# A change to a kernel

A Trainium2 kernel in Tile for eight cores. Each change is traced through the code before it is run; then its result is given, and at the end why.

## The inputs

From the reference program:

~~~python
D_MODEL = 1024
BATCH = 1
SEQ = 1024
DEPTH = 1
N_ATTN_HEADS = 4
ATTN_HEAD_DIM = 64
ATTN_V_DIM = 2 * ATTN_HEAD_DIM
ATTN_QK_WIDTH = N_ATTN_HEADS * 2 * ATTN_HEAD_DIM
ATTN_WIDTH = N_ATTN_HEADS * ATTN_V_DIM
ROPE_THETA = 10000.0
Q_BLOCK = 128
CONV_WIDTH = 512
CONV_SIZE = 3
PEER_HEADS = 8
PEER_N_KEYS = 128
PEER_N_EXPERTS = PEER_N_KEYS * PEER_N_KEYS
PEER_HALF_DIM = 128
PEER_TOPK = 16
TOKEN_CHUNK = 128
NORM_EPS = 1e-6
IN_SIZES = (ATTN_QK_WIDTH, ATTN_QK_WIDTH, ATTN_WIDTH, CONV_WIDTH, CONV_WIDTH, CONV_WIDTH, D_MODEL, D_MODEL)
IN_WIDTH = 2 * ATTN_QK_WIDTH + ATTN_WIDTH + 3 * CONV_WIDTH + 2 * D_MODEL
kernel_name = "hybrid_diffattn_shortconv_peer_block"
_drawn_inputs = setup_float32
def setup_float32(seed: int = 0) -> dict:
    key = jax.random.key(0)
    ks = jax.random.split(key, 20)
    f32 = jnp.float32
    n = lambda k, shape, sc: jax.random.normal(k, shape, f32) * sc
    return {
        "x": n(ks[0], (BATCH, SEQ, D_MODEL), 1.0),
        "attn_norm_w": 1.0 + n(ks[1], (DEPTH, D_MODEL), 0.01),
        "w_in": n(ks[2], (DEPTH, D_MODEL, IN_WIDTH), D_MODEL ** -0.5),
        "lambda_q1": n(ks[3], (DEPTH, ATTN_HEAD_DIM), 0.1),
        "lambda_k1": n(ks[4], (DEPTH, ATTN_HEAD_DIM), 0.1),
        "lambda_q2": n(ks[5], (DEPTH, ATTN_HEAD_DIM), 0.1),
        "lambda_k2": n(ks[6], (DEPTH, ATTN_HEAD_DIM), 0.1),
        "subln_w": 1.0 + n(ks[7], (DEPTH, ATTN_V_DIM), 0.01),
        "conv_w": n(ks[8], (DEPTH, CONV_SIZE, CONV_WIDTH), CONV_SIZE ** -0.5),
        "w_proj_attn": n(ks[9], (DEPTH, ATTN_WIDTH, D_MODEL), ATTN_WIDTH ** -0.5),
        "w_proj_conv": n(ks[10], (DEPTH, CONV_WIDTH, D_MODEL), CONV_WIDTH ** -0.5),
        "w_out": n(ks[11], (DEPTH, D_MODEL, D_MODEL), D_MODEL ** -0.5),
        "ffn_norm_w": 1.0 + n(ks[12], (DEPTH, D_MODEL), 0.01),
        "w_query": n(ks[13], (DEPTH, D_MODEL, PEER_HEADS * 2 * PEER_HALF_DIM), D_MODEL ** -0.5),
        "sub_keys": n(ks[14], (DEPTH, PEER_HEADS, 2, PEER_N_KEYS, PEER_HALF_DIM), PEER_HALF_DIM ** -0.5),
        "expert_u": n(ks[15], (DEPTH, PEER_N_EXPERTS, D_MODEL), D_MODEL ** -0.5),
        "expert_v": n(ks[16], (DEPTH, PEER_N_EXPERTS, D_MODEL), PEER_HEADS ** -0.5),
        "final_norm_w": 1.0 + n(ks[17], (D_MODEL,), 0.01),
    }
def setup_float32(seed=0):
    import zlib
    import numpy as np
    out = dict(_drawn_inputs(seed))
    spreads = {}
    factors = {'attn_norm_w': 2.833,
     'lambda_q1': 12.741,
     'lambda_q2': 64.0,
     'subln_w': 40.488,
     'ffn_norm_w': 28.192,
     'final_norm_w': 33.034,
     'lambda_k1': 3.14}
    for name, (base, spread) in spreads.items():
        noise = np.random.default_rng([zlib.crc32(name.encode()), seed]).standard_normal(out[name].shape)
        drawn = base * np.exp(spread * noise) if base else spread * noise
        out[name] = __import__('jax').numpy.asarray(drawn.astype(out[name].dtype))
    for name, factor in factors.items():
        out[name] = (out[name] * factor).astype(out[name].dtype)
    return out
def setup_inputs():
    return {k: jnp.asarray(v).astype(jnp.bfloat16) for k, v in setup_float32(0).items()}
~~~

## The kernel

This version passes the check below. Parts that the changes do not touch are left out, as marked.

~~~python
import ml_dtypes
import numpy as np
import concourse.bass as bass
from concourse import mybir
BF = mybir.dt.bfloat16
F16 = mybir.dt.float16
F32 = mybir.dt.float32
FR = mybir.dt.float32r
U32 = mybir.dt.uint32
ALU = mybir.AluOpType
ACTF = mybir.ActivationFunctionType
AX = mybir.AxisListType
GRP = [list(range(8))]
# ... lines 14 to 16 left out
def _tables():
# ... lines 18 to 29 left out
    iota16 = np.repeat(np.arange(128, dtype=np.float32)[:, None], 16, 1).reshape(-1)
    iotar = np.repeat(np.arange(16, dtype=np.float32), 128)
    return c2, s2, perm, ident, iota16, iotar
def kernel(tc, ins, outs):
# ... lines 34 to 40 left out
    d_small = nc.inline_tensor(np.broadcast_to(np.concatenate([iota16_np, iotar_np])[None], (128, 4096)).astype(ml_dtypes.bfloat16), name="tabiota")
    pid = nc.sync.partition_id()
    pida = nc.scalar.partition_id()
    persist = tc.alloc_tile_pool(name="persist", bufs=1, side="left")
    uT = persist.tile([128, 8, 2048], BF, name="uT")
    keysT = persist.tile([128, 16, 128], BF, name="keysT")
# ... lines 47 to 49 left out
    idf = persist.tile([128, 128], F32, name="idf")
    idh = persist.tile([128, 128], F16, name="idh")
# ... lines 52 to 60 left out
    post = tc.alloc_tile_pool(name="post", bufs=1, side="left")
# ... lines 62 to 68 left out
    def pst(nm, tag, shape=(128, 512), dt=F32):
        return ps.tile(list(shape), dt, name=nm, tag=tag, bufs={"s": 3, "pj": 2, "st": 2, "mr": 1}[tag])
    def HS(hf):
        return slice(hf * 512, (hf + 1) * 512)
# ... lines 73 to 125 left out
        for R in range(8):
# ... lines 127 to 150 left out
        for hf in range(2):
            nc.tensor.matmul(ssp[hf][:], lhsT=ones[:], rhs=PTb[:, k, HS(hf)], start=first, stop=last)
    def qkmm(k):
        for hf in range(2):
# ... lines 155 to 174 left out
    tg = [t1("tg") for g in range(2)]
# ... lines 176 to 208 left out
        for hf in range(2):
# ... lines 210 to 212 left out
        for hf in range(2):
            yield from job_conv(hf)
        yield from job_proj(640, 768, 1, done_g(1))
        for hf in range(2):
# ... lines 217 to 220 left out
        for _ in range(n):
# ... lines 222 to 254 left out
    with tc.manual_schedule(engines=ALLE):
        def send(k, dst, src, pat, **kw):
            n0 = cc.remote_dma_broadcast_einops(dst, src, remote_sem=cc.sems[k], rearrange=pat, **kw)
            cc.wait_inc(cc.sems[k], n0, acquire=[dst])
# ... lines 259 to 263 left out
        for hf in range(2):
# ... lines 265 to 303 left out
        for hf in range(2):
# ... lines 305 to 307 left out
        for hf in range(2):
# ... lines 309 to 337 left out
        for hf in range(2):
# ... lines 339 to 389 left out
        coll = tc.collective(replica_groups=GRP, shared_outs=[O[:], cvr[:], thr[:]], sems=4, stream="o")
        cc = coll.__enter__()
# ... lines 392 to 419 left out
        nc.vector.tensor_tensor(out=at16[:], in0=dif[:], in1=small[:, 16:20].unsqueeze(2).to_broadcast([128, 4, 128]), op=ALU.mult)
        nc.scalar.preload_act_table_set("natural_log_exp_and_others")
        send_th(0)
        coll.__exit__(None, None, None)
        attn.release()
        wvp = tc.alloc_tile_pool(name="wvp", bufs=1, side="right", reuse_waits="tile")
# ... lines 426 to 434 stand in the diff
            qs = slice(q8 * 256, q8 * 256 + 256)
            dq = nc.sync.dma_start(out=wqs[q8][:], in_=ins["w_query"][0].rearrange("(k p) n -> p k n", p=128)[:, :, qs])
            tc.add_manual_dep(dq.ins, a_.ins.name, mybir.DependencyInfo(mybir.DependencyClass.Sync, mybir.DependencyReason.DATA))
        coll = tc.collective(replica_groups=GRP, shared_outs=[hnT[:]], sems=1)
        cc = coll.__enter__()
        mg = post.tile([128, 8, 128], F16, name="mg")
        def ycv(hf):
            ycp = pst("ycp", "s")
# ... lines 443 to 476 left out
        hfw = post.tile([128, 1024], F16, name="hfw", tag="mh", bufs=2)
        dgr = post.tile([128, 128], F16, name="dgr")
        for a, c0, c1 in ((0, 0, 512), (1, 512, 768), (2, 768, 1024)):
            nc.vector.scalar_tensor_tensor(out=h_sb[:, c0:c1], in0=hps[c0 // 512][:, c0 % 512:c0 % 512 + c1 - c0], scalar=8.0, in1=x_own[:, c0:c1], op0=ALU.mult, op1=ALU.add)
            nc.scalar.activation(junk[:, 0:c1 - c0], h_sb[:, c0:c1], ACTF.Square, scale=1.0 / 32, accum_out=small[:, 25 + a:26 + a])
        nc.vector.tensor_scalar(out=small[:, 23:24], in0=small[:, 25:26], scalar1=small[:, 26:27], scalar2=1e-6, op0=ALU.add, op1=ALU.add)
        for hf in range(2):
            nc.vector.tensor_tensor(out=hfw[:, HS(hf)], in0=h_sb[:, HS(hf)], in1=fwr[:, HS(hf)], op=ALU.mult)
        nc.scalar.activation(small[:, 24:25], small[:, 27:28], ACTF.Ln, bias=small[:, 23:24], scale=1.0)
        nc.scalar.activation(small[:, 22:23], small[:, 24:25], ACTF.Exp, scale=-0.5)
# ... lines 487 to 492 stand in the diff
            hnps.append(hnp)
            for k in range(4):
                nc.tensor.matmul(hnp[:, k * 128:(k + 1) * 128], lhsT=hfw[:, (hf * 4 + k) * 128:(hf * 4 + k + 1) * 128], rhs=dgr[:], start=True, stop=True)
        for hf in range(2):
# ... lines 497 to 514 stand in the diff
        nc.vector.memset(iotar[0:1, 0:1, 0:1, 0:1], 0.0)
        n0 = cc.remote_dma_broadcast_einops(hnT[:], hnTd[:], remote_sem=cc.sems[0], repeat="R p k t -> S p R k t")
        cc.wait_inc(cc.sems[0], n0, acquire=[hnT[:]])
        coll.__exit__(None, None, None)
    inp.release()
    wts.release()
# ... lines 521 to 527 stand in the diff
    qTp = gat.tile([128, 16, 128], F16, name="qTp")
    sps = [psS.tile([128, 4, 128], F32, name="sps%d" % q) for q in range(4)]
    s1 = gat.tile([128, 16, 128], F32, name="s1")
    vv = gat.tile([128, 16, 16], F32, name="vv")
    ix = gat.tile([128, 16, 16], U32, name="ix")
    def top16(q4):
        hs = range(q4 * 4, q4 * 4 + 4)
        for i in hs:
            nc.vector.max(out=vv[:, i, 0:8], in_=sps[q4][:, i % 4, :])
        for i in hs:
            nc.vector.match_replace(out=s1[:, i, :], in_to_replace=vv[:, i, 0:8], in_values=sps[q4][:, i % 4, :], imm_value=-3.0e38)
        for i in hs:
            nc.vector.max_index(out=ix[:, i, 0:8], in_max=vv[:, i, 0:8], in_values=sps[q4][:, i % 4, :])
        for i in hs:
            nc.vector.max(out=vv[:, i, 8:16], in_=s1[:, i, :])
        for i in hs:
            nc.vector.max_index(out=ix[:, i, 8:16], in_max=vv[:, i, 8:16], in_values=s1[:, i, :])
    def ublock(a, mids={}):
        ups = [psU.tile([128, 512], F32, name="up", tag="o%d" % hf, bufs=2) for hf in range(2)]
        for hf in range(2):
# ... lines 548 to 563 stand in the diff
                hpi = q4 * 4 + m
                for k in range(8):
                    nc.tensor.matmul(qp[:, m * 128:(m + 1) * 128], lhsT=wqs[hpi // 2][:, k, (hpi % 2) * 128:(hpi % 2 + 1) * 128], rhs=hnTs[:, k, :], start=(k == 0), stop=(k == 7))
# ... lines 567 to 575 stand in the diff
            nc.sync.dma_start_transpose(out=uT[:, k, 1024:2048], in_=ins["expert_u"][0][bass.ds(pid * 2048 + 1024, 1024), k * 128:(k + 1) * 128])
# ... lines 577 to 603 stand in the diff
        for a in range(1, 7):
# ... lines 605 to 642 stand in the diff
        nc.vector.tensor_tensor(out=ent[:, 2].rearrange("p k h -> p h k"), in0=ex2[:], in1=gs[:, 8:16].unsqueeze(2).to_broadcast([128, 8, 16]), op=ALU.mult)
        entT = ffn.tile([128, 3, 128], BF, name="entT")
        psS.release()
        psG = tc.alloc_tile_pool(name="psG", bufs=1, space=bass.MemoryType.PSUM, reuse_waits="tile")
        ep = psG.tile([128, 512], F32, name="ep", tag="g", bufs=2)
        ep2 = psG.tile([128, 512], F32, name="ep", tag="g", bufs=2)
        def ept():
            for w in range(2):
                nc.tensor.transpose(ep[:, w * 128:(w + 1) * 128], ent[:, w].rearrange("p k h -> p (k h)"), idf[:])
            nc.vector.tensor_copy(entT[:, 0:2].rearrange("p a b -> p (a b)"), ep[:, 0:256])
# ... lines 653 to 730 stand in the diff
                    pend.append(b)
                elif i % 8 == 1:
                    flush()
        def vzero():
            for hf in range(2):
                nc.tensor.matmul(accV[hf][:], lhsT=zz[:], rhs=V[0][:, 0, HS(hf)], start=True, stop=False, skip_group_check=True)
        def vquad(q):
            flush()
            for hf in range(2):
# ... lines 740 to 746 stand in the diff
            acs[0] = gp_.tile([128, 2, 512], FR, name="acs", tag="oa", bufs=2)
            nc.scalar.copy(acs[0][:, 0], accV[0][:])
            nc.vector.tensor_copy(acs[0][:, 1], accV[1][:])
        def vsum_b():
            for hf in range(2):
                yp = psG.tile([128, 512], F32, name="yp", tag="g", bufs=2)
                nc.tensor.matmul(yp[96:128, :], lhsT=sel32[:], rhs=acs[0][:, hf], start=True, stop=True)
                yps.append(yp)
        def vsum_c():
            nc.scalar.copy(y_sb[96:128, 0:512], yps[0][96:128, :])
            nc.vector.tensor_copy(y_sb[96:128, 512:1024], yps[1][96:128, :])
        Av = A[:].rearrange("p a (r t) -> p a r t", r=8)
        Ws = {}
# ... lines 760 to 770 stand in the diff
            for a in range(alo, ahi):
# ... lines 772 to 778 stand in the diff
            with tc.collective(replica_groups=GRP, shared_outs=[ysl], shared_ins=[src], sems=1, stream="p") as cc:
# ... lines 780 to 799 stand in the diff
            nc.vector.tensor_tensor(out=h2[q, cs], in0=y_sb[q, cs], in1=h_sb[q, cs], op=ALU.add)
        def hsq(lo, hi, c0, c1, a):
            q, cs = slice(lo, hi), slice(c0, c1)
            nc.scalar.activation(jk[q, cs], h2[q, cs], ACTF.Square, scale=1.0 / 32, accum_out=small[q, 28 + a:29 + a])
        def norm(lo, hi, c0, c1, a):
            hadd(lo, hi, c0, c1)
            hsq(lo, hi, c0, c1, a)
        def rstd(q, a, bias):
            nc.scalar.activation(small[q, 31:32], small[q, 28 + a:29 + a], ACTF.Ln, bias=bias, scale=1.0)
            nc.scalar.activation(small[q, 32:33], small[q, 31:32], ACTF.Exp, scale=-0.5)
        def scale(lo, hi):
            rstd(slice(lo, hi), 0, eps[lo:hi])
            scl(lo, hi)
        def scl(lo, hi):
            q = slice(lo, hi)
            nc.vector.scalar_tensor_tensor(out=fo[q], in0=h2[q], scalar=small[q, 32:33], in1=fnr[q], op0=ALU.mult, op1=ALU.mult)
        def gather(lo, hi, st="f"):
            p = slice(lo, hi)
            with tc.collective(replica_groups=GRP, shared_outs=[fa[p]], sems=1, stream=st) as cc:
                n0 = cc.remote_dma_broadcast_einops(fa[p], fo[p], remote_sem=cc.sems[0], repeat="R p n -> S p R n")
                cc.wait_inc(cc.sems[0], n0, acquire=[fa[p]])
            nc.sync.dma_start(out=outv[p], in_=fa[p])
        def final(lo, hi):
            norm(lo, hi, 0, 1024, 0)
            scale(lo, hi)
            gather(lo, hi)
# ... lines 826 to 850 stand in the diff
        udot(2)
        gstep(2)
        wmul(0, (2,))
        ublock(15)
        free.extend(range(8, 16))
        gstep(4)
        wmul(0, (3,))
        udot(2)
# ... lines 859 to 876 stand in the diff
                if j == 4 and b == 0:
                    gsend(5)
                    reduce_(3, pte, 0, 1024)
                    gather(0, 32)
                gstep((3, 2, 3, 2)[b])
                if b == 0 and 1 <= j < 4:
                    gsend(j + 1)
                if b == 1 and 1 <= j < 4:
                    reduce_(j - 1, pte, 0, 1024)
                udot(DOT[j][b])
                if b == 2:
                    wmul(j + 1)
                if j == 3 and b == 0:
                    nc.scalar.preload_act_table_set("natural_log_exp_and_others")
                if j == 3 and b == 2:
                    norm(0, 32, 0, 1024, 0)
                    scale(0, 32)
                if j == 4 and b == 1:
                    gstep(64)
                if j == 4 and b == 3:
                    norm(32, 64, 0, 1024, 0)
                    rstd(slice(32, 64), 0, eps[32:64])
        reduce_(4, evac(4), 0, 1024)
        vquad(7)
# ... lines 901 to 935 stand in the diff
        def fmul(c0, c1):
            nc.vector.tensor_tensor(out=h2f[q, c0:c1], in0=h2[q, c0:c1], in1=fnr[q, c0:c1], op=ALU.mult)
        hadd(64, 80, 0, 1024)
# ... lines 939 to 944 stand in the diff
        gat2(3, 64, 80)
        piece(2, opl, 896, 1024)
        psum(0, 512, 0)
        fmul(0, 512)
        psum(512, 896, 1)
        psum(896, 1024, 2)
        nc.vector.tensor_scalar(out=small[q, 33:34], in0=small[q, 28:29], scalar1=small[q, 29:30], scalar2=1e-6, op0=ALU.add, op1=ALU.add)
        fmul(512, 1024)
        rstd(q, 2, small[q, 33:34])
        nc.vector.tensor_scalar(out=fo[q], in0=h2f[q], scalar1=small[q, 32:33], scalar2=None, op0=ALU.mult)
# ... lines 955 to 962 left out
~~~

## The check

Each version is built for the chip and then run in the instruction-level simulator with its race detector on. The run must end, and the outputs must be finite and agree with the reference within bounds. A version can fail by a data race, a semaphore race, a deadlock, NaN or inf, wrong values, a read of memory that it has not written, or a refusal by the build. The simulator fills memory that was never written with NaN and refuses most reads of bytes that still belong to an earlier tile. Tile gives a tile its slot at its first write; tiles of one tag take their slots in the order in which the code first writes them, while other ready work may be reordered; a deadlock over slots is found when the kernel is built.

## Change 1, to the kernel above

~~~diff
--- before.py
+++ after.py
@@ -426,9 +426,14 @@
         wqs = [wvp.tile([128, 8, 256], BF, name="wqs", tag="wv%d" % p) for p in range(8)]
         iota16 = wvp.tile([128, 128, 16], BF, name="iota16")
         iotar = wvp.tile([128, 16, 16, 8], BF, name="iotar")
-        hnT = wvp.tile([128, 8, 8, 96], F16, name="hnT", tag="hnT")
-        hnTd = wvp.tile([128, 8, 96], F16, name="hnTd")
+        hnT = wvp.tile([128, 8, 8, 88], F16, name="hnT", tag="hnT")
+        hnTd = wvp.tile([128, 8, 88], F16, name="hnTd")
         hrep = wvp.tile([128, 1024], F16, name="hrep")
+        hrepB = wvp.tile([128, 1024], F16, name="hrepB")
+        maskB = wvp.tile([128, 32], BF, name="maskB")
+        maskk = wvp.tile([128, 16], F32, name="maskk")
+        selR = wvp.tile([128, 16, 8], BF, name="selR")
+        sel32b = wvp.tile([128, 32], BF, name="sel32b")
         mask4 = wvp.tile([128, 32], BF, name="mask4")
         sel32 = wvp.tile([128, 32], FR, name="sel32")
         for q8, a_ in enumerate((af["o"], af["cv"], af_th1, af_th0, af_th0, af_th0, af_th0, af_th0)):
@@ -487,6 +492,8 @@
         nc.vector.tensor_scalar(out=dgr[:], in0=idh[:], scalar1=small[:, 22:23], scalar2=None, op0=ALU.mult)
         dg4 = post.tile([128, 4, 32], F16, name="dg4")
         nc.vector.tensor_copy(dg4[:], dgr[:, 96:128].unsqueeze(1).to_broadcast([128, 4, 32]))
+        dgB = post.tile([128, 16, 8], F16, name="dgB")
+        nc.vector.tensor_copy(dgB[:], dgr[:, 88:96].unsqueeze(1).to_broadcast([128, 16, 8]))
         hnps, hrps = [], []
         for hf in range(2):
             hnp = pst("hnp", "s")
@@ -497,18 +504,29 @@
             hrp = pst("hrp", "st")
             hrps.append(hrp)
             nc.tensor.matmul(hrp[:], lhsT=dg4[:].rearrange("p g t -> p (g t)"), rhs=hfw[:, HS(hf)], start=True, stop=True)
+        hrb = pst("hrb", "pj")
+        nc.tensor.matmul(hrb[:], lhsT=dgB[:].rearrange("p g t -> p (g t)"), rhs=hfw[:, HS(0)], start=True, stop=True)
         for hf in range(2):
             hv = hnps[hf][:].rearrange("p (k t) -> p k t", k=4)
             if hf == 0:
                 nc.scalar.copy(hnTs[:, 0:2, :], hv[:, 0:2, :])
                 nc.scalar.copy(hnTs[:, 2:4, :], hv[:, 2:4, :])
-                nc.scalar.copy(hnTd[:, 0:4, :], hv[:, :, 0:96])
+                nc.scalar.copy(hnTd[:, 0:4, :], hv[:, :, 0:88])
             else:
                 nc.vector.tensor_copy(hnTs[:, 4:8, :], hv)
-                nc.vector.tensor_copy(hnTd[:, 4:8, :], hv[:, :, 0:96])
+                nc.vector.tensor_copy(hnTd[:, 4:8, :], hv[:, :, 0:88])
         for hf in range(2):
             nc.vector.tensor_copy(hrep[:, HS(hf)], hrps[hf][:])
+        nc.scalar.copy(hrepB[:, HS(0)], hrb[:])
+        hrb = pst("hrb", "pj")
+        nc.tensor.matmul(hrb[:], lhsT=dgB[:].rearrange("p g t -> p (g t)"), rhs=hfw[:, HS(1)], start=True, stop=True)
+        nc.scalar.copy(hrepB[:, HS(1)], hrb[:])
+        nc.vector.memset(maskB[:], 0.0)
+        nc.vector.tensor_copy(selR[:], idh[:, 88:96].unsqueeze(1).to_broadcast([128, 16, 8]))
         with nc.allow_low_precision(reason="zeros and ones"):
+            nc.vector.reduce_sum(maskB[:, 24:32], idh[:].rearrange("p (g t) -> p t g", t=8), axis=AX.X)
+            nc.vector.reduce_sum(maskk[:], idh[:].rearrange("p (g t) -> p g t", t=8), axis=AX.X)
+            nc.vector.reduce_sum(sel32b[:], idf[:].rearrange("p (c t) -> p t c", c=4), axis=AX.X)
             nc.vector.reduce_sum(mask4[:], idh[:].rearrange("p (g t) -> p t g", g=4), axis=AX.X)
             nc.vector.reduce_sum(sel32[:], idf[:].rearrange("p (c t) -> p t c", c=4), axis=AX.X)
         nc.vector.memset(iota16[0:1, 0:1, 0:1], 0.0)
@@ -521,7 +539,32 @@
     post.release()
     ps.release()
     ffn = tc.alloc_tile_pool(name="ffn", bufs=1, side="left", reuse_waits="tile")
-    A = ffn.tile([128, 16, 768], BF, name="A")
+    A = ffn.tile([128, 16, 704], BF, name="A")
+    gix = ffn.tile([128, 40], U32, name="gix")
+    ggt = ffn.tile([128, 40], F32, name="ggt")
+    lo4 = slice(96, 128)
+    LENT = [("h2", 2, 1), ("h2f", 1, 1), ("jk", 1, 1), ("fo", 1, 1), ("y_sb", 1, 1), ("pt", 1, 2), ("pt", 1, 2)]
+    GB = {8 * c + k: uT[:, k, c * 1024:(c + 1) * 1024] for c in range(2) for k in range(8)}
+    for tg, n, nb in LENT:
+        ge = ffn.tile([128, n, 1024], BF, name="ge", tag=tg, bufs=nb)
+        for i in range(n):
+            GB[len(GB) + 4] = ge[:, i]
+    free = list(range(20, 28))
+    closed = []
+    slot = {}
+    nxt = {"u": 0, "v": 0}
+    U8 = [[("u", 8 * k + i) for i in range(8)] for k in range(5)]
+    V8 = [[("v", 8 * k + i) for i in range(8)] for k in range(5)]
+    seq = U8[0] + U8[1] + U8[2] + V8[0] + U8[3] + V8[1] + U8[4] + V8[2] + V8[3] + V8[4]
+    def gstep(n):
+        for _ in range(n):
+            if seq and free:
+                kind, i = seq.pop(0)
+                c = slot[kind, i] = free.pop(0)
+                nc.gpsimd.indirect_dma_start(out=GB[c], out_offset=None, in_=ins["expert_" + kind][0],
+                                             in_offset=bass.IndirectOffsetOnAxis(ap=gix[:, i:i + 1], axis=0))
+    def give(cs):
+        free.extend(c for c in cs if c < (20 if closed else 25))
     psU = tc.alloc_tile_pool(name="psU", bufs=1, space=bass.MemoryType.PSUM, reuse_waits="tile")
     psS = tc.alloc_tile_pool(name="psS", bufs=1, space=bass.MemoryType.PSUM, reuse_waits="tile")
     gat = tc.alloc_tile_pool(name="gat", bufs=1, side="left", reuse_waits="tile")
@@ -548,16 +591,73 @@
             for k in range(8):
                 if (hf, k) in mids:
                     mids[hf, k]()
-                nc.tensor.matmul(ups[hf][:, 0:384], lhsT=uT[:, k, a * 128:(a + 1) * 128], rhs=hnT[:, hf * 4:hf * 4 + 4, k, :],
+                nc.tensor.matmul(ups[hf][:, 0:352], lhsT=uT[:, k, a * 128:(a + 1) * 128], rhs=hnT[:, hf * 4:hf * 4 + 4, k, :],
                                  start=(k == 0), stop=(k == 7))
-            nc.scalar.activation(A[:, a, hf * 384:(hf + 1) * 384], ups[hf][:, 0:384], ACTF.Gelu)
+            nc.scalar.activation(A[:, a, hf * 352:(hf + 1) * 352], ups[hf][:, 0:352], ACTF.Gelu)
             if (hf, 8) in mids:
                 mids[hf, 8]()
+    cand = gat.tile([128, 8, 5, 16], F32, name="cand")
+    candf = cand[:].rearrange("p h a b -> p h (a b)")
+    cand2 = gat.tile([128, 8, 80], F32, name="cand2")
+    top = gat.tile([128, 8, 16], F32, name="top")
+    pos = gat.tile([128, 8, 16], U32, name="pos")
+    ent = gat.tile([128, 3, 16, 8], F32, name="ent")
+    rr = gat.tile([128, 2, 8, 16], U32, name="rr")
+    bt = gat.tile([128, 4, 8, 16], U32, name="bt")
+    rf = gat.tile([128, 2, 2, 16, 4], BF, name="rf")
+    ixf = gat.tile([128, 2, 2, 16, 4], BF, name="ixf")
+    def level2(hh):
+        hs = range(hh * 4, hh * 4 + 4)
+        sl = slice(hh * 4, hh * 4 + 4)
+        for blk, (r0, nr, w) in enumerate(((0, 1, 16), (1, 1, 16), (2, 2, 8), (4, 4, 4), (8, 8, 2))):
+            nc.vector.tensor_tensor(out=cand[:, sl, blk].rearrange("p h (a b) -> p h a b", a=nr),
+                                    in0=vv[:, 8 * hh:8 * hh + 8:2, r0:r0 + nr].unsqueeze(3).to_broadcast([128, 4, nr, w]),
+                                    in1=vv[:, 8 * hh + 1:8 * hh + 8:2, 0:w].unsqueeze(2).to_broadcast([128, 4, nr, w]), op=ALU.add)
+        for h in hs:
+            nc.vector.max(out=top[:, h, 0:8], in_=candf[:, h, :])
+        for h in hs:
+            nc.vector.match_replace(out=cand2[:, h, :], in_to_replace=top[:, h, 0:8], in_values=candf[:, h, :], imm_value=-3.0e38)
+        for h in hs:
+            nc.vector.max_index(out=pos[:, h, 0:8], in_max=top[:, h, 0:8], in_values=candf[:, h, :])
+        for h in hs:
+            nc.vector.max(out=top[:, h, 8:16], in_=cand2[:, h, :])
+        for h in hs:
+            nc.vector.max_index(out=pos[:, h, 8:16], in_max=top[:, h, 8:16], in_values=cand2[:, h, :])
+    def look(hh):
+        sl = slice(hh * 4, hh * 4 + 4)
+        P, B = pos[:, sl], [bt[:, i, sl] for i in range(4)]
+        R = [rr[:, i, sl] for i in range(2)]
+        nc.vector.tensor_scalar(out=B[0], in0=P, scalar1=15, scalar2=None, op0=ALU.bitwise_and)
+        nc.vector.tensor_scalar(out=B[1], in0=P, scalar1=15, scalar2=16, op0=ALU.bitwise_and, op1=ALU.bitwise_or)
+        nc.vector.tensor_scalar(out=B[2], in0=P, scalar1=4, scalar2=None, op0=ALU.logical_shift_right)
+        nc.vector.tensor_scalar(out=B[3], in0=B[2], scalar1=-1.0, scalar2=5.0, op0=ALU.mult, op1=ALU.add)
+        nc.vector.tensor_tensor(out=R[0], in0=B[1], in1=B[3], op=ALU.logical_shift_right)
+        nc.vector.tensor_tensor(out=B[2], in0=R[0], in1=B[3], op=ALU.logical_shift_left)
+        nc.vector.scalar_tensor_tensor(out=R[1], in0=B[2], scalar=15, in1=B[0], op0=ALU.bitwise_and, op1=ALU.bitwise_xor)
+        for w in range(2):
+            nc.vector.tensor_copy(rf[:, hh, w].rearrange("p k h -> p h k"), R[w])
+            nc.vector.tensor_copy(ixf[:, hh, w].rearrange("p r h -> p h r"), ix[:, 8 * hh + w:8 * hh + 8:2, :])
+        eqs = [gat.tile([128, 16, 64], BF, name="eq", bufs=4) for w in range(2)]
+        for w, eq in enumerate(eqs):
+            nc.vector.tensor_tensor(out=eq[:], in0=rf[:, hh, w].rearrange("p k h -> p (k h)").unsqueeze(1).to_broadcast([128, 16, 64]),
+                                    in1=iotar[:, :, 0:8, :].rearrange("p r k h -> p r (k h)"), op=ALU.is_equal)
+        for w, eq in enumerate(eqs):
+            nc.vector.tensor_tensor(out=eq[:].rearrange("p r (k h) -> p r k h", h=4), in0=eq[:].rearrange("p r (k h) -> p r k h", h=4),
+                                    in1=ixf[:, hh, w].unsqueeze(2).to_broadcast([128, 16, 16, 4]), op=ALU.mult)
+        for n in (8, 4, 2):
+            for eq in eqs:
+                nc.vector.tensor_tensor(out=eq[:, 0:n, :], in0=eq[:, 0:n, :], in1=eq[:, n:2 * n, :], op=ALU.add)
+        for w, eq in enumerate(eqs):
+            nc.vector.tensor_tensor(out=ent[:, w, :, sl], in0=eq[:, 0, :].rearrange("p (k h) -> p k h", h=4), in1=eq[:, 1, :].rearrange("p (k h) -> p k h", h=4), op=ALU.add)
+        for g in range(4):
+            nc.vector.scalar_tensor_tensor(out=gix[32 * g:32 * g + 32, 16 * hh:16 * hh + 16].rearrange("p (k h) -> p k h", h=4), in0=ent[lo4, 0, 4 * g:4 * g + 4, sl], scalar=128.0,
+                                           in1=ent[lo4, 1, 4 * g:4 * g + 4, sl], op0=ALU.mult, op1=ALU.add)
     with tc.manual_schedule(engines=ALLE):
         def keymm(q4):
             for hpi in range(q4 * 4, q4 * 4 + 4):
                 nc.tensor.matmul(sps[q4][:, hpi % 4, :], lhsT=qTp[:, hpi, :], rhs=keysT[:, hpi, :], start=True, stop=True)
             top16(q4)
+        nc.sync.dma_start(out=iotar[:].rearrange("p a b c -> p (a b c)"), in_=d_small[:, 2048:4096])
         for q4 in range(4):
             qp = psU.tile([128, 512], F32, name="qp", tag="o%d" % (q4 % 2), bufs=2)
             for m in range(4):
@@ -567,9 +667,11 @@
             nc.scalar.copy(qTp[:, q4 * 4:q4 * 4 + 4, :].rearrange("p a b -> p (a b)"), qp[:, 0:512])
             if q4 >= 1:
                 keymm(q4 - 1)
+            if q4 == 2:
+                level2(0)
+                look(0)
         ublock(0, {(0, 8): lambda: keymm(3)})
         V = [wvp.tile([128, 2, 1024], BF, name="V", tag="wv%d" % p) for p in range(8)]
-        nc.sync.dma_start(out=iotar[:].rearrange("p a b c -> p (a b c)"), in_=d_small[:, 2048:4096])
         nc.sync.dma_start(out=iota16[:].rearrange("p a b -> p (a b)"), in_=d_small[:, 0:2048])
         nc.gpsimd.tensor_copy(uT[0:1, :, 1024:1025], hnT[0:1, 0, :, 0:1])
         for k in range(8):
@@ -577,27 +679,8 @@
         nc.sync.dma_start(out=fnr[:], in_=ins["final_norm_w"].rearrange("(o n) -> o n", o=1).to_broadcast([128, 1024]))
         for p in range(8):
             nc.sync.dma_start(out=V[p][:], in_=ins["expert_v"][0][bass.ds(pid * 2048 + p * 256, 256), :].rearrange("(a p) n -> p a n", p=128))
-        cand = gat.tile([128, 8, 5, 16], F32, name="cand")
-        for blk, (r0, nr, w) in enumerate(((0, 1, 16), (1, 1, 16), (2, 2, 8), (4, 4, 4), (8, 8, 2))):
-            nc.vector.tensor_tensor(out=cand[:, :, blk].rearrange("p h (a b) -> p h a b", a=nr),
-                                    in0=vv[:, 0::2, r0:r0 + nr].unsqueeze(3).to_broadcast([128, 8, nr, w]),
-                                    in1=vv[:, 1::2, 0:w].unsqueeze(2).to_broadcast([128, 8, nr, w]), op=ALU.add)
-        candf = cand[:].rearrange("p h a b -> p h (a b)")
-        cand2 = gat.tile([128, 8, 80], F32, name="cand2")
-        top = gat.tile([128, 8, 16], F32, name="top")
-        pos = gat.tile([128, 8, 16], U32, name="pos")
-        for h4 in range(2):
-            hs = range(h4 * 4, h4 * 4 + 4)
-            for h in hs:
-                nc.vector.max(out=top[:, h, 0:8], in_=candf[:, h, :])
-            for h in hs:
-                nc.vector.match_replace(out=cand2[:, h, :], in_to_replace=top[:, h, 0:8], in_values=candf[:, h, :], imm_value=-3.0e38)
-            for h in hs:
-                nc.vector.max_index(out=pos[:, h, 0:8], in_max=top[:, h, 0:8], in_values=candf[:, h, :])
-            for h in hs:
-                nc.vector.max(out=top[:, h, 8:16], in_=cand2[:, h, :])
-            for h in hs:
-                nc.vector.max_index(out=pos[:, h, 8:16], in_max=top[:, h, 8:16], in_values=cand2[:, h, :])
+        gstep(8)
+        level2(1)
         ex = gat.tile([128, 8, 16], F32, name="ex")
         nc.vector.tensor_tensor(out=ex[:], in0=top[:], in1=top[:, :, 0:1].to_broadcast([128, 8, 16]), op=ALU.subtract)
         ex2 = gat.tile([128, 8, 16], F32, name="ex2")
@@ -605,38 +688,7 @@
             ublock(a)
         nc.scalar.activation(ex2[:], ex[:], ACTF.Exp)
         nc.scalar.preload_act_table_set("gelu_and_others")
-        ent = gat.tile([128, 3, 16, 8], F32, name="ent")
-        rr = gat.tile([128, 2, 8, 16], U32, name="rr")
-        bt = gat.tile([128, 4, 8, 16], U32, name="bt")
-        nc.vector.tensor_scalar(out=bt[:, 0], in0=pos[:], scalar1=15, scalar2=None, op0=ALU.bitwise_and)
-        nc.vector.tensor_scalar(out=bt[:, 1], in0=pos[:], scalar1=15, scalar2=16, op0=ALU.bitwise_and, op1=ALU.bitwise_or)
-        nc.vector.tensor_scalar(out=bt[:, 2], in0=pos[:], scalar1=4, scalar2=None, op0=ALU.logical_shift_right)
-        nc.vector.tensor_scalar(out=bt[:, 3], in0=bt[:, 2], scalar1=-1.0, scalar2=5.0, op0=ALU.mult, op1=ALU.add)
-        nc.vector.tensor_tensor(out=rr[:, 0], in0=bt[:, 1], in1=bt[:, 3], op=ALU.logical_shift_right)
-        nc.vector.tensor_tensor(out=bt[:, 2], in0=rr[:, 0], in1=bt[:, 3], op=ALU.logical_shift_left)
-        nc.vector.scalar_tensor_tensor(out=rr[:, 1], in0=bt[:, 2], scalar=15, in1=bt[:, 0], op0=ALU.bitwise_and, op1=ALU.bitwise_xor)
-        rf = gat.tile([128, 2, 16, 8], BF, name="rf")
-        ixf = gat.tile([128, 2, 16, 8], BF, name="ixf")
-        for w in range(2):
-            nc.vector.tensor_copy(rf[:, w].rearrange("p k h -> p h k"), rr[:, w])
-            nc.vector.tensor_copy(ixf[:, w].rearrange("p r h -> p h r"), ix[:, w::2, :])
-        eqs = [gat.tile([128, 16, 128], BF, name="eq", bufs=2) for w in range(2)]
-        for w, eq in enumerate(eqs):
-            nc.vector.tensor_tensor(out=eq[:], in0=rf[:, w].rearrange("p k h -> p (k h)").unsqueeze(1).to_broadcast([128, 16, 128]),
-                                    in1=iotar[:].rearrange("p r k h -> p r (k h)"), op=ALU.is_equal)
-        for w, eq in enumerate(eqs):
-            nc.vector.tensor_tensor(out=eq[:].rearrange("p r (k h) -> p r k h", h=8), in0=eq[:].rearrange("p r (k h) -> p r k h", h=8),
-                                    in1=ixf[:, w].unsqueeze(2).to_broadcast([128, 16, 16, 8]), op=ALU.mult)
-        for n in (8, 4, 2):
-            for eq in eqs:
-                nc.vector.tensor_tensor(out=eq[:, 0:n, :], in0=eq[:, 0:n, :], in1=eq[:, n:2 * n, :], op=ALU.add)
-        for w, eq in enumerate(eqs):
-            nc.vector.tensor_tensor(out=ent[:, w].rearrange("p k h -> p (k h)"), in0=eq[:, 0, :], in1=eq[:, 1, :], op=ALU.add)
-        gix = ffn.tile([128, 32], U32, name="gix")
-        ggt = ffn.tile([128, 32], F32, name="ggt")
-        lo4 = slice(96, 128)
-        for g in range(4):
-            nc.vector.scalar_tensor_tensor(out=gix[32 * g:32 * g + 32].rearrange("p (k h) -> p k h", h=8), in0=ent[lo4, 0, 4 * g:4 * g + 4], scalar=128.0, in1=ent[lo4, 1, 4 * g:4 * g + 4], op0=ALU.mult, op1=ALU.add)
+        look(1)
         gs = gat.tile([128, 16], F32, name="gs")
         nc.vector.reduce_sum(gs[:, 0:8], ex2[:], axis=AX.X)
         nc.vector.reciprocal(gs[:, 8:16], gs[:, 0:8])
@@ -653,78 +705,84 @@
         def ept2():
             nc.tensor.transpose(ep2[:, 0:128], ent[:, 2].rearrange("p k h -> p (k h)"), idf[:])
             nc.vector.tensor_copy(entT[:, 2], ep2[:, 0:128])
-        for a in range(7, 9):
+        for a in range(7, 10):
             ublock(a)
-        ublock(9, {(0, 2): ept, (1, 2): ept2})
+        ublock(10, {(0, 4): ept, (0, 8): ept2})
         for g in range(4):
-            nc.vector.tensor_copy(ggt[32 * g:32 * g + 32].rearrange("p (k h) -> p k h", h=8), ent[lo4, 2, 4 * g:4 * g + 4])
+            nc.vector.tensor_copy(ggt[32 * g:32 * g + 32, 0:32].rearrange("p (b k h) -> p k b h", b=2, h=4), ent[lo4, 2, 4 * g:4 * g + 4].rearrange("p k (b h) -> p k b h", b=2))
+        entb = wvp.tile([128, 3, 128], BF, name="entb", tag="hnTd")
+        nc.vector.tensor_copy(entb[:], ent[:].rearrange("p w k h -> p w (k h)"))
         gat.release()
         gp_ = tc.alloc_tile_pool(name="gp", bufs=1, side="left", reuse_waits="tile")
         Grs = []
         oas, obs, Gss = {}, {}, {}
+        def setb():
+            epb = psG.tile([128, 3, 16, 8], F32, name="epb", tag="g", bufs=2)
+            nc.tensor.matmul(epb[:].rearrange("p w k h -> p (w k h)"), lhsT=selR[:].rearrange("p g t -> p (g t)"), rhs=entb[:].rearrange("p w f -> p (w f)"), start=True, stop=True)
+            eb = gp_.tile([128, 3, 16, 8], F32, name="eb", tag="pr", bufs=3)
+            er = gp_.tile([128, 3, 8], F32, name="er")
+            nc.vector.tensor_tensor(out=eb[:], in0=epb[:], in1=maskk[:].unsqueeze(1).unsqueeze(3).to_broadcast([128, 3, 16, 8]), op=ALU.mult)
+            nc.vector.reduce_sum(er[:], eb[:].rearrange("p w k h -> p w h k"), axis=AX.X)
+            nc.vector.scalar_tensor_tensor(out=gix[:, 32:40], in0=er[:, 0], scalar=128.0, in1=er[:, 1], op0=ALU.mult, op1=ALU.add)
+            nc.vector.tensor_copy(ggt[:, 32:40], er[:, 2])
+        def ntok(j):
+            return 16 if j < 5 else 8
         def onehot(j):
-            ts = slice(16 * j, 16 * j + 16)
+            n = ntok(j)
+            ts = slice(16 * j, 16 * j + n)
             oa = gp_.tile([128, 128, 16], BF, name="oa", bufs=2)
             ob = gp_.tile([128, 128, 16], BF, name="ob", bufs=2)
             for w, o in ((0, oa), (1, ob)):
-                nc.vector.tensor_tensor(out=o[:], in0=iota16[:], in1=entT[:, w, ts].unsqueeze(1).to_broadcast([128, 128, 16]), op=ALU.is_equal)
-            nc.vector.tensor_tensor(out=oa[:], in0=oa[:], in1=entT[:, 2, ts].unsqueeze(1).to_broadcast([128, 128, 16]), op=ALU.mult)
+                nc.vector.tensor_tensor(out=o[:, :, 0:n], in0=iota16[:, :, 0:n], in1=entT[:, w, ts].unsqueeze(1).to_broadcast([128, 128, n]), op=ALU.is_equal)
+            nc.vector.tensor_tensor(out=oa[:, :, 0:n], in0=oa[:, :, 0:n], in1=entT[:, 2, ts].unsqueeze(1).to_broadcast([128, 128, n]), op=ALU.mult)
             oas[j], obs[j] = oa, ob
         def gmm(j, b):
             if b == 0:
-                Gss[j] = gp_.tile([128, 8, 16, 16], BF, name="Gs", bufs=2)
+                Gss[j] = gp_.tile([128, 2048], BF, name="Gs", bufs=2)
+            Gv = Gss[j][:, 0:128 * ntok(j)].rearrange("p (s a t) -> p s a t", s=8, a=16)
             gpp = psG.tile([128, 4, 128], F32, name="gpp", tag="g", bufs=2)
             for t in range(4):
                 nc.tensor.matmul(gpp[:, t, :], lhsT=obs[j][:, :, 4 * b + t], rhs=oas[j][:, :, 4 * b + t], start=True, stop=True)
-            nc.scalar.copy(Gss[j][:, :, :, 4 * b:4 * b + 4], gpp[:].rearrange("p t (s a) -> p s a t", s=8))
+            nc.scalar.copy(Gv[:, :, :, 4 * b:4 * b + 4], gpp[:].rearrange("p t (s a) -> p s a t", s=8))
         def gsend(j):
             Gs = Gss[j]
-            Gr = gp_.tile([128, 8, 16, 16], BF, name="Gr", bufs=3)
-            with tc.collective(replica_groups=GRP, shared_outs=[Gr[:]], sems=1, stream="g") as cc:
-                n0 = cc.remote_dma_broadcast_einops(Gr[:].rearrange("p r a t -> p r (a t)"), Gs[:].rearrange("p s a t -> p s (a t)"),
+            nf = 128 * ntok(j)
+            Gr = gp_.tile([128, 2048], BF, name="Gr", bufs=3)
+            with tc.collective(replica_groups=GRP, shared_outs=[Gr[:, 0:nf]], sems=1, stream="g") as cc:
+                n0 = cc.remote_dma_broadcast_einops(Gr[:, 0:nf].rearrange("p (r f) -> p r f", r=8), Gs[:, 0:nf].rearrange("p (s f) -> p s f", s=8),
                                                     remote_sem=cc.sems[0], rearrange="R p S f -> S p R f")
-                cc.wait_inc(cc.sems[0], n0, acquire=[Gr[:]])
-            Grs.append(Gr)
-        GB = [uT[:, k, c * 1024:(c + 1) * 1024] for c in range(2) for k in range(8)]
-        dots = gp_.tile([128, 32], F32, name="dots")
-        gl = gp_.tile([128, 2, 32], F32, name="gl")
-        wbd = gp_.tile([128, 32, 32], BF, name="wbd")
+                cc.wait_inc(cc.sems[0], n0, acquire=[Gr[:, 0:nf]])
+            Grs.append(Gr[:, 0:nf].rearrange("p (r a t) -> p a r t", r=8, a=16))
+        GX = [wvp.tile([128, 2, 1024], BF, name="gx", tag="iotar"), gp_.tile([128, 2, 1024], BF, name="gx2")]
+        GB.update({16 + 2 * k + i: GX[k][:, i] for k in range(2) for i in range(2)})
+        free += list(range(8)) + list(range(16, 20))
+        dots = gp_.tile([128, 40], F32, name="dots")
+        gl = gp_.tile([128, 2, 40], F32, name="gl")
+        wbd = persist.tile([128, 40, 32], BF, name="wbd", tag="keysT")
         accV = [psG.tile([128, 512], F32, name="accV%d" % hf) for hf in range(2)]
         zz = gp_.tile([128, 128], BF, name="zz")
         nc.vector.memset(zz[:], 0.0)
-        U8 = [[("u", 8 * k + i) for i in range(8)] for k in range(4)]
-        V8 = [[("v", 8 * k + i) for i in range(8)] for k in range(4)]
-        seq = U8[0] + U8[1] + U8[2] + V8[0] + U8[3] + V8[1] + V8[2] + V8[3]
-        free = list(range(8))
-        slot = {}
-        nxt = {"u": 0, "v": 0}
-        def gstep(n):
-            for _ in range(n):
-                if seq and free:
-                    kind, i = seq.pop(0)
-                    c = slot[kind, i] = free.pop(0)
-                    nc.gpsimd.indirect_dma_start(out=GB[c], out_offset=None, in_=ins["expert_" + kind][0],
-                                                 in_offset=bass.IndirectOffsetOnAxis(ap=gix[:, i:i + 1], axis=0))
         pend = []
         def flush():
             while pend:
                 b = pend.pop(0)
                 nc.vector.tensor_tensor(out=gl[:, 1, b], in0=gl[:, 0, b], in1=ggt[:, b], op=ALU.mult)
-                nc.vector.tensor_tensor(out=wbd[:, b], in0=gl[:, 1, b].unsqueeze(2).to_broadcast([128, 8, 32]), in1=mask4[:].unsqueeze(1).to_broadcast([128, 8, 32]), op=ALU.mult)
+                nc.vector.tensor_tensor(out=wbd[:, b], in0=gl[:, 1, b].unsqueeze(2).to_broadcast([128, 8, 32]), in1=(mask4 if b.start < 32 else maskB)[:].unsqueeze(1).to_broadcast([128, 8, 32]), op=ALU.mult)
         def udot(n=1):
             for _ in range(n):
                 i = nxt["u"]
-                if i == 32 or ("u", i) not in slot:
+                if i == 40 or ("u", i) not in slot:
                     return
                 nxt["u"] = i + 1
                 c = slot["u", i]
                 pr = gp_.tile([128, 1024], BF, name="pr", bufs=3)
+                hr = hrep if i < 32 else hrepB
                 if i < 14 and i % 4 == 3:
-                    nc.vector.scalar_tensor_tensor(out=pr[:], in0=GB[c], scalar=1.0, in1=hrep[:], op0=ALU.mult, op1=ALU.mult, accum_out=dots[:, i:i + 1])
+                    nc.vector.scalar_tensor_tensor(out=pr[:], in0=GB[c], scalar=1.0, in1=hr[:], op0=ALU.mult, op1=ALU.mult, accum_out=dots[:, i:i + 1])
                 else:
-                    nc.vector.tensor_tensor(out=pr[:], in0=GB[c], in1=hrep[:], op=ALU.mult)
+                    nc.vector.tensor_tensor(out=pr[:], in0=GB[c], in1=hr[:], op=ALU.mult)
                     nc.scalar.activation(pr[:], pr[:], ACTF.Copy, accum_out=dots[:, i:i + 1])
-                free.append(c)
+                give([c])
                 if i % 8 == 7:
                     b = slice(i - 7, i + 1)
                     nc.scalar.activation(gl[:, 0, b], dots[:, b], ACTF.Gelu)
@@ -740,7 +798,20 @@
                 for c in range(4):
                     i = 4 * q + c
                     nc.tensor.matmul(accV[hf][32 * c:32 * c + 32, :], lhsT=wbd[:, i, :], rhs=GB[slot["v", i]][:, HS(hf)], start=False, stop=(i == 31), skip_group_check=True)
-            free.extend(slot["v", 4 * q + c] for c in range(4))
+            give(slot["v", 4 * q + c] for c in range(4))
+        acsB = []
+        def vsetb():
+            flush()
+            acsB.append(gp_.tile([128, 2, 512], BF, name="acsB", tag="ob", bufs=2))
+            for hf in range(2):
+                yb_ = psG.tile([128, 512], F32, name="yb_", tag="g", bufs=2)
+                for i in range(32, 40):
+                    c = i % 4
+                    nc.tensor.matmul(yb_[32 * c:32 * c + 32, :], lhsT=wbd[:, i, :], rhs=GB[slot["v", i]][:, HS(hf)], start=(i < 36), stop=(i >= 36), skip_group_check=True)
+                if hf == 0:
+                    nc.scalar.copy(acsB[0][:, 0], yb_[:])
+                else:
+                    nc.vector.tensor_copy(acsB[0][:, 1], yb_[:])
         acs = {}
         yps = []
         def vsum_a():
@@ -760,11 +831,12 @@
         ops = {}
         def wmul(j, qs=range(4)):
             if j not in Ws:
-                Ws[j] = gp_.tile([128, 16, 8, 16], BF, name="W", bufs=2)
+                Ws[j] = gp_.tile([128, 2048], BF, name="W", bufs=2)
+                Ws[j] = Ws[j][:, 0:128 * ntok(j)].rearrange("p (a r t) -> p a r t", a=16, r=8)
             W = Ws[j]
             for hf in qs:
                 asl = slice(hf * 4, hf * 4 + 4)
-                nc.vector.tensor_tensor(out=W[:, asl], in0=Av[:, asl, :, 16 * j:16 * j + 16], in1=Grs[j][:].rearrange("p r a t -> p a r t")[:, asl], op=ALU.mult)
+                nc.vector.tensor_tensor(out=W[:, asl], in0=Av[:, asl, :, 16 * j:16 * j + ntok(j)], in1=Grs[j][:, asl], op=ALU.mult)
         def vmm(j, alo, ahi, hfs=(0, 1)):
             if j not in ops:
                 ops[j] = [psU.tile([128, 512], F32, name="op2", tag="o%d" % hf, bufs=2) for hf in range(2)]
@@ -772,7 +844,11 @@
                 for hf in hfs:
                     nc.tensor.matmul(ops[j][hf][:], lhsT=Ws[j][:, a].rearrange("p r t -> p (r t)"), rhs=V[a // 2][:, a % 2, hf * 512:(hf + 1) * 512],
                                      start=(a == 0), stop=(a == 15))
-        y_sb = gp_.tile([128, 1024], BF, name="y_sb")
+        def vhalf(op, alo, ahi, c0, c1):
+            for a in range(alo, ahi):
+                c = a % 2
+                nc.tensor.matmul(op[64 * c:64 * c + 64, 0:c1 - c0], lhsT=Ws[5][:, a].rearrange("p r t -> p (r t)"), rhs=V[a // 2][:, a % 2, c0:c1],
+                                 start=(a < 2), stop=(a >= 14), skip_group_check=True)
         def reduce_(j, pt, c0, c1):
             ysl = y_sb[16 * j:16 * j + 16, c0:c1]
             src = pt[:, 0:c1 - c0]
@@ -780,20 +856,16 @@
                 n0 = cc.remote_dma_broadcast_einops(ysl, src, remote_sem=cc.sems[0], reduce="R (S i) n -> S i n", op=ALU.add)
                 cc.wait_inc(cc.sems[0], n0, acquire=[ysl], acquire_for_writing=[src])
         def evac(j):
-            pt = gp_.tile([128, 1024], BF, name="pt", bufs=2)
+            pt = ffn.tile([128, 1024], BF, name="pt", bufs=2)
             nc.scalar.copy(pt[:, 0:512], ops[j][0][:])
             nc.vector.tensor_copy(pt[:, 512:1024], ops[j][1][:])
             return pt
         def evac_half(j, hf):
-            pt = gp_.tile([128, 1024], BF, name="pt", bufs=2)
+            pt = ffn.tile([128, 1024], BF, name="pt", bufs=2)
             for c0, c1 in ((0, 512), (512, 768))[hf:hf + 1]:
                 nc.scalar.copy(pt[:, 0:c1 - c0], ops[j][hf][:, 0:c1 - c0])
                 reduce_(j, pt, c0, c1)
         fa = wvp.tile([128, 8, 1024], BF, name="fa", tag="hnT")
-        h2f = gp_.tile([128, 1024], F16, name="h2f")
-        h2 = gp_.tile([128, 1024], F32, name="h2")
-        jk = gp_.tile([128, 1024], BF, name="jk")
-        fo = gp_.tile([128, 1024], BF, name="fo")
         outv = out[0].rearrange("(r p) n -> p r n", p=128)
         def hadd(lo, hi, c0, c1):
             q, cs = slice(lo, hi), slice(c0, c1)
@@ -826,25 +898,24 @@
         def gmm4(j):
             for b in range(4):
                 gmm(j, b)
-        gstep(8)
+        gstep(12)
         onehot(0)
-        ublock(10)
+        udot(2)
+        ublock(11)
         gmm4(0)
         gsend(0)
+        udot(3)
+        gstep(3)
+        onehot(1)
+        ublock(12)
+        setb()
         udot(2)
-        ublock(11)
-        udot(2)
-        gstep(4)
-        onehot(1)
         wmul(0, (0,))
-        ublock(12)
-        gmm4(1)
-        udot(2)
         gstep(2)
         ublock(13)
-        udot(3)
+        gmm4(1)
+        gsend(1)
         gstep(3)
-        gsend(1)
         wmul(0, (1,))
         onehot(2)
         ublock(14)
@@ -859,18 +930,27 @@
         sel16 = gp_.tile([128, 32], BF, name="sel16")
         nc.vector.memset(sel16[:], 0.0)
         with nc.allow_low_precision(reason="zeros and ones"):
-            nc.vector.reduce_sum(sel16[:, 16:32], idh[:].rearrange("p (r i) -> p i r", r=8), axis=AX.X)
+            nc.vector.reduce_sum(sel16[:, 16:24], idh[:].rearrange("p (r i) -> p i r", i=8), axis=AX.X)
         vzero()
-        DOT = {0: (0, 2, 1, 2), 1: (0, 2, 1, 2), 2: (0, 2, 2, 2), 3: (3, 0, 0, 0), 4: (0, 0, 0, 0)}
-        QUAD = {(1, 2): 0, (1, 3): 1, (3, 0): 2, (3, 1): 3, (4, 0): 4, (4, 1): 5, (4, 3): 6}
+        DOT = {0: (0, 2, 1, 2), 1: (0, 2, 1, 2), 2: (0, 2, 2, 2), 3: (2, 2, 2, 2), 4: (0, 0, 0, 0)}
+        QUAD = {(1, 2): 0, (1, 3): 1, (2, 2): 2, (2, 3): 3, (3, 2): 4, (3, 3): 5, (4, 3): 6}
         for j in range(5):
+            if j == 1:
+                closed.append(1)
+                free = [c for c in free if c < 20]
+                y_sb = ffn.tile([128, 1024], BF, name="y_sb")
+            if j == 3:
+                h2f = ffn.tile([128, 1024], F16, name="h2f")
+                h2 = ffn.tile([128, 1024], F32, name="h2")
+                jk = ffn.tile([128, 1024], BF, name="jk")
+                fo = ffn.tile([128, 1024], BF, name="fo")
             if j >= 1:
                 pte = evac(j - 1)
             if j + 3 < 6:
                 onehot(j + 3)
             for b in range(4):
                 vmm(j, 4 * b, 4 * b + 4)
-                if j + 2 < 6:
+                if j + 2 < 6 and 4 * b < ntok(j + 2):
                     gmm(j + 2, b)
                 if (j, b) in QUAD:
                     vquad(QUAD[j, b])
@@ -901,35 +981,34 @@
         vsum_a()
         scl(32, 64)
         gather(32, 64)
-        vmm(5, 0, 4, (0,))
+        ops[5] = [psU.tile([128, 512], F32, name="op2", tag="o%d" % hf, bufs=2) for hf in range(2)]
+        vhalf(ops[5][0], 0, 4, 0, 512)
         vsum_b()
         vsum_c()
         hadd(96, 128, 0, 1024)
-        vmm(5, 4, 16, (0,))
+        vhalf(ops[5][0], 4, 16, 0, 512)
         hsq(96, 128, 0, 1024, 0)
         rstd(slice(96, 128), 0, eps[96:128])
         rb = gp_.tile([128, 1024], BF, name="rb", tag="pr", bufs=3)
         co = tc.collective(replica_groups=GRP, shared_outs=[rb[:], fa[64:128]], sems=6, stream="q")
         cc = co.__enter__()
         opl = psU.tile([128, 512], F32, name="op2", tag="o0", bufs=2)
-        for c in range(2):
-            for a in range(16):
-                nc.tensor.matmul((ops[5][1], opl)[c][:, 0:384 - 256 * c], lhsT=Ws[5][:, a].rearrange("p r t -> p (r t)"), rhs=V[a // 2][:, a % 2, 512 + c * 384:896 + c * 128],
-                                 start=(a == 0), stop=(a == 15))
+        vhalf(ops[5][1], 0, 16, 512, 896)
         def gat2(k, lo, hi):
             p = slice(lo, hi)
             n0 = cc.remote_dma_broadcast_einops(fa[p], fo[p], remote_sem=cc.sems[k], repeat="R p n -> S p R n")
             cc.wait_inc(cc.sems[k], n0, acquire=[fa[p]])
             nc.sync.dma_start(out=outv[p], in_=fa[p])
         def piece(k, ps_, c0, c1):
-            pt = gp_.tile([128, 1024], BF, name="pt", bufs=2)
+            pt = ffn.tile([128, 1024], BF, name="pt", bufs=2)
             src, dst = pt[:, 0:c1 - c0], rb[:, c0:c1]
             nc.scalar.copy(src, ps_[:, 0:c1 - c0])
-            n0 = cc.remote_dma_broadcast_einops(dst, src, remote_sem=cc.sems[k], rearrange="R (S i) n -> S (R i) n")
+            n0 = cc.remote_dma_broadcast_einops(dst, src, remote_sem=cc.sems[k], rearrange="R (c S i) n -> S (c R i) n", sizes={"c": 2})
             cc.wait_inc(cc.sems[k], n0, acquire=[dst])
         def psum(c0, c1, a):
             yr = psG.tile([128, 512], F32, name="yr", tag="g", bufs=2)
-            nc.tensor.matmul(yr[64:96, 0:c1 - c0], lhsT=sel16[:], rhs=rb[:, c0:c1], start=True, stop=True)
+            nc.tensor.matmul(yr[64:96, 0:c1 - c0], lhsT=sel16[:], rhs=rb[:, c0:c1], start=True, stop=False)
+            nc.tensor.matmul(yr[64:96, 0:c1 - c0], lhsT=sel32b[:], rhs=acsB[0][:].rearrange("p a b -> p (a b)")[:, c0:c1], start=False, stop=True)
             nc.vector.tensor_tensor(out=h2[q, c0:c1], in0=yr[q, 0:c1 - c0], in1=h_sb[q, c0:c1], op=ALU.add)
             hsq(64, 96, c0, c1, a)
         q = slice(64, 96)
@@ -939,6 +1018,8 @@
         scl(96, 128)
         piece(0, ops[5][0], 0, 512)
         gat2(4, 96, 128)
+        vsetb()
+        vhalf(opl, 0, 16, 896, 1024)
         hsq(64, 80, 0, 1024, 0)
         scale(64, 80)
         piece(1, ops[5][1], 512, 896)
~~~

### Trace

1. The hunks in order.
- 426: `hnT`/`hnTd` shrink to 88 tokens. `hrepB`, `maskB`, `maskk`, `selR`, `sel32b` join `wvp`.
- 487/497: `dgB` in `post`; two `hrb` PSUM tiles on tag `pj`; the new masks are filled.
- 521: `A` is 704 wide, `gix`/`ggt` 40 wide. Eight `ge` row buffers sit on tags `h2`, `h2f`, `jk`, `fo`, `y_sb`, `pt`, as `GB` 20 to 27. `seq` has 40 "u" and 40 "v" entries.
- 548-638: ublock uses 352 columns; `level2`/`look` work on half the heads; `iotar` is loaded earlier.
- 653: `entb` (tag `hnTd`), `setb`, `ntok`, `GX`; `wbd` [128,40,32] moves to `persist` tag `keysT`; `give`.
- 740-780: `vsetb` with `acsB` (tag `ob`), `vhalf`, `pt` in `ffn`.
- 826-939: new order of gathers, dots and quads; new `DOT`/`QUAD`; the tail for batch 5.

2. Token split. 5*16+8 = 88, so `ntok` covers `A`'s 8*88 = 704 columns and each ublock half covers 352. Tokens 96-127 use 32 lookups. Tokens 88-95 use 8*128 = 1024 lookups, which is 8 more gathers, columns 32-39. The counts agree.

3. Are the set B selectors right? `dgB` gives row p = 8g+t the token 88+t. `selR` has the same (g t) order, and `maskk[p,g]` is one for p//8 = g, so `er` picks k = p//8 for each head. `maskB[:, 24:32]` puts token t at column 24+t, `sel32b` folds p%32, and `yr[64:96]` then puts it on partition 88+t. `sel16[:, 16:24]` puts batch 5 on 80-87. All 128 rows of `hrepB` are filled, one half from each `hrb`. Consistent.

4. `look` by halves. At q4 = 2, `keymm(0)` and `keymm(1)` have filled `vv` 0-7, which is all that `level2(0)` reads. `iotar` is loaded before the loop. `gix[.., 16*hh:16*hh+16]` orders columns 16hh+4k+h, and `ggt`'s "(b k h)" gives the same. The first `gstep(8)` needs columns 0-7, which `look(0)` writes. Closed there.

5. Operands. In `setb`, `epb` is 384*4 = 1536 bytes, within a 2 KiB bank, and the multiply has one PSUM input. `vhalf` opens one group on rows 0-63 (a = 0) and one on 64-127 (a = 1). The Trainium skill, "PSUM — Partial Sum Buffer", says `first_mm` clears bits by bank and 32-partition quadrant, so neither group clears the other. `vsetb` opens quadrant c once, at i = 32+c, and adds at 36+c.

6. Do the `ge` buffers outlive their owners' turn? First trips: `gstep(8)` puts u0-u7 in 20-27. `gstep(12)` puts u8-u15 in 0-7 and u16-u19 in 16-19. `udot(2)` and `udot(3)` return 20-24. `gstep(3)` puts u20-u22 in 20-22, and `gstep(2)` puts u23 in 23 and v0 in 24. `gstep(3)` then finds `free` empty.

Next, `udot(2)` takes u7 and u8 (u5 and u6 went after `setb`), v1 goes to 0, v2-v5 to 8-11, and `udot(2)` takes u9 and u10. v0 is read by `vquad(0)` at j = 1, and u20-u23 are dotted by j = 2, b = 2. Their tags' next tiles are `h2`, `h2f`, `jk`, `fo`, first written at j = 3, b = 2. `pt` and `y_sb` follow u5-u7, dotted before the loop. No cycle over these slots appears.

7. Does every "u" gather get its dot? The calls before the loop are 2 (after `onehot(0)`), 3 (after `gsend(0)`), 2 (after `setb`), 2 (after `ublock(14)`), 2 (after `wmul(0, (3,))`), together 11: u0 to u10. In the loop `DOT` gives j = 0: 5, j = 1: 5, j = 2: 6, j = 3: `(2, 2, 2, 2)` = 8, j = 4: `(0, 0, 0, 0)` = 0, together 24. So 35 dots, u0 to u34.

The old calls were 2+2+2+3+2+2 = 13, and its `DOT` summed to 19, giving exactly 32. The new constant in `if i == 40 or ...` asks for 40.

8. Could another call supply u35-u39? The loop prints one `udot(DOT[j][b])` per trip. Lines 877 to 900 are all printed, and the hunks at 901 and 939 hold no `udot`. `vsetb` calls `flush()`, which only empties `pend`. The unseen lines 955 to 962 come after `vsetb`. No printed call makes the difference.

9. What hangs on u39? Gelu runs under `if i % 8 == 7:`, and `pend.append(b)` follows it. At u31 (j = 3, b = 2) the block 24-31 is appended, and `vquad(5)` flushes it at b = 3. For block 32-39 the trigger i = 39 never comes. So `gl[:, 0, 32:40]` is not written, and `flush` never writes `wbd[:, 32:40]`. `wbd` has no memset; its only writer is `nc.vector.tensor_tensor(out=wbd[:, b], ...)` in `flush`.

10. Does the code reach the read? The v gathers: at j = 4, b = 1, `gstep(64)` has 8 slots left and takes v31 to v38. `vquad(6)` at b = 3 returns slots 3, 4, 5, 14, and the `gstep(2)` after it puts v39 in 3. So `slot["v", i]` exists for 32-39 and no key error stops the build. After `gat2(4, 96, 128)` comes `vsetb()`, with `lhsT=wbd[:, i, :]` for i = 32 to 39.

11. What do those bytes hold? Column 32 begins at 32*32*2 = 2048 bytes into the slot. `wbd` takes the `keysT` slot of 16*128*2 = 4096 bytes, so bytes 2048 to 2560 still carry the earlier tile's key values. The simulator refuses such a read.

12. Remaining places. `rb` is filled by "(c R i)", 2*8*8 = 128 rows, and `acsB` (2048 bytes) fits `ob` (4096). `Gelu` for u31 now follows the preload of `natural_log_exp_and_others`. The Trainium skill, "ScalarE: Activation LUTs", says a back-end pass puts a load before each activation that needs one, so this costs time. The growth of `wvp`, about 2.4 KB, cannot be set against a printed total.

13. Weighing. The missing five dots are certain on every schedule, since they are a count in Python. They leave `wbd[:, 32:40]` unwritten before the matmuls of `vsetb` read it. No earlier race or slot cycle was found. If the check let the stale bytes through, tokens 88-95 would come out wrong. The forecast is a refused read of memory the tile never wrote.

Verdict before the run: it reads memory that it has not written, or goes out of bounds (chance of passing: 4 in 100).

### Result

The version read memory that it had not written, or went out of bounds.

~~~text
concourse.bass_interp.WorkerFailure: Worker process crashed during simulation: 1 (exit code 1), 2 (exit code 1), 3 (exit code 1), 4 (exit code 1), 5 (exit code 1), 6 (exit code 1), 7 (exit code 1), 8 (exit code 1)
Worker 1 raised RuntimeError: Attempt to read data for sbuf tensor wbd_1655 (id: 146) accessed memory that's potentially conflicting with
- keysT_102 (line 46, id: 7)
(The other workers' errors are in this exception's `raised`, and on stderr.)
~~~

## Trying a fix

Steps 7 to 11 found this fault: 35 dots leave `wbd[:, 32:40]` unwritten, so worker 1's read of `wbd_1655` meets `keysT_102`, the earlier owner of its slot. The repair supplies five dots in `DOT`'s row 4, where u35 to u39 are already gathered.

~~~diff
--- before.py
+++ after.py
@@ -933,5 +933,5 @@
             nc.vector.reduce_sum(sel16[:, 16:24], idh[:].rearrange("p (r i) -> p i r", i=8), axis=AX.X)
         vzero()
-        DOT = {0: (0, 2, 1, 2), 1: (0, 2, 1, 2), 2: (0, 2, 2, 2), 3: (2, 2, 2, 2), 4: (0, 0, 0, 0)}
+        DOT = {0: (0, 2, 1, 2), 1: (0, 2, 1, 2), 2: (0, 2, 2, 2), 3: (2, 2, 2, 2), 4: (2, 2, 1, 0)}
         QUAD = {(1, 2): 0, (1, 3): 1, (2, 2): 2, (2, 3): 3, (3, 2): 4, (3, 3): 5, (4, 3): 6}
         for j in range(5):
~~~

With 11 + 29 = 40 dots, u39 at j = 4, b = 2 appends block 32-39, and `vquad(6)` flushes it before `vsetb`. No `udot` finds its gather missing, as u39 is gathered at j = 2, b = 3. `gstep(64)` then finds 10 slots and takes v31 to v39. The extra Gelu builds like u31's. The main risk is a fault hidden behind `vsetb`, in the batch 5 tail or the values, which no run has yet reached. Chance of passing: 77 in 100.

The patched version was refused by the build.

~~~text
(Matmult: I-2658)Source Kernel "test_kernel:timed_kernel"File "kernel.py",line 824 [INTERNAL_ERROR] [NCC_IXCG864] ISA check failed - Please open a support ticket at https:/issues/new. You may also be able to obtain more information using the 'XLA_IR_DEBUG' and 'XLA_HLO_DEBUG' environment variables.
~~~

### A second try, on top of the first

The unwritten read is gone; the build now refuses another instruction. Counting down from the diff's new line 798 puts line 824 on the matmul of `vsum_b`: `lhsT=sel32[:]`, `rhs=acs[0][:, hf]`, both float32r. The change leaves that line alone, and its shapes and output rows are those that built before. What can differ is where the operands lie: `er` adds 96 bytes to `gp_`, and `wvp` has new tiles. Likely a float32r operand has lost an alignment the instruction wants; the cut-down message names no rule. The repair supplies operands free of the float32r form. `vquad` already builds bfloat16 matmuls with 32 columns into rows 96 to 127, so `sel32` and `acs` become bfloat16, rather than padding towards an unknown boundary.

~~~diff
--- before.py
+++ after.py
@@ -436,5 +436,5 @@
         sel32b = wvp.tile([128, 32], BF, name="sel32b")
         mask4 = wvp.tile([128, 32], BF, name="mask4")
-        sel32 = wvp.tile([128, 32], FR, name="sel32")
+        sel32 = wvp.tile([128, 32], BF, name="sel32")
         for q8, a_ in enumerate((af["o"], af["cv"], af_th1, af_th0, af_th0, af_th0, af_th0, af_th0)):
             qs = slice(q8 * 256, q8 * 256 + 256)
@@ -816,5 +816,5 @@
         yps = []
         def vsum_a():
-            acs[0] = gp_.tile([128, 2, 512], FR, name="acs", tag="oa", bufs=2)
+            acs[0] = gp_.tile([128, 2, 512], BF, name="acs", tag="oa", bufs=2)
             nc.scalar.copy(acs[0][:, 0], accV[0][:])
             nc.vector.tensor_copy(acs[0][:, 1], accV[1][:])
~~~

The refused matmul becomes the same form as `vquad`'s, which builds. `sel32` holds zeros and ones, exact in bfloat16. `acs` needs 2048 bytes of a 4096-byte slot. Rounding the four partial sums of tokens 96 to 127 adds an error like that of `pt` for the other tokens, and `y_sb` is bfloat16 anyway. The risks are that the refusal rests on something other than float32r, or that a later fault in the tail still waits. Chance of passing: 77 in 100.

The patched version passed the check.

The pass confirms both patches together: 40 dots fill the block that `vsetb` reads, and the matmul builds. The patched version was not run on a chip. It gives up float32r in `sel32` and `acs`; no run tested either alone or showed the alignment guess. "The unwritten read is gone" was not yet shown by a build refusal. "`gstep(64)` then finds 10 slots" is false: it finds 12 and takes v31 to v39 into nine.

## Why change 1 failed

The rule that decides the first fault is the check's own: most reads of bytes that still belong to an earlier tile are refused, and the read of `wbd` by `vsetb` was. Before the change 13 dots in six calls and a `DOT` sum of 19 reached the limit of 32, so `flush` had filled each block before its quad; `wbd` then had a tile of its own in `gp_`. By the code a chip would be harmed too (not run), since old key values would serve as weights.

The second fault is a refusal by the build: an instruction must pass the instruction-set check. The message does not give the rule that the float32r matmul of `vsum_b` broke, and the first try had changed only counts in `DOT`. The matmul and the tile declarations that the second try blames were already in change 1, whose run reached the simulator, so the messages do not show why the refusal came only then. The runs bear out that the bfloat16 form is accepted. They do not bear out that an alignment was lost.

The trace in hindsight. The forecast was right, and by the true cause. Step 7's count decided it: 11 + 24 = 35 against 40.

Step 2 is false in "Tokens 96-127 use 32 lookups": they use 32*128 = 4096 lookups, in 32 gathers.

Step 6 is false for one tile in "first written at j = 3, b = 2": `h2f` is first written in `fmul`, after the loop.

Step 13 is too narrow in "tokens 88-95 would come out wrong". The unwritten columns also lack `maskB`'s zeros, so all 32 stale columns reach `yr[64:96]`, and rows 80-87 would be wrong too.

The slot walk in steps 6 and 10 recounts correctly, v39 in slot 3 included. The failing version reached the simulator, so the growth of `wvp` that step 12 left open did fit. No step weighed whether the matmul of `vsum_b`, a line outside the diff, would still build; the first try's run showed that it did not, and the patched version passed with bfloat16 operands there.

To carry over. When a change raises a loop's total, as here from 32 to 40 columns, add up every call that advances the counter, and check that the last block's trigger fires before any read of the columns it fills.
